# A change to a kernel

A Trainium2 kernel in Tile. Each change is traced through the code before it is run; then its result is given, and at the end why.

## The inputs

From the reference program:

~~~python
D_MODEL = 1024
BATCH = 1
SEQ = 1024
DEPTH = 1
CHUNK = 64
Q_BLOCK = 128
SB_HEADS = 16
SB_HEAD_DIM = D_MODEL // SB_HEADS
SB_WIDTH = SB_HEADS * SB_HEAD_DIM
CONV_WIDTH = D_MODEL
CONV_K = 3
N_BRANCH = 2
FFN_HIDDEN = -(-8 * D_MODEL // (3 * 256)) * 256
IN_WIDTH = 3 * SB_WIDTH + 3 * CONV_WIDTH + N_BRANCH * D_MODEL
EPS = 1e-6
kernel_name = "stickbreak_shortconv_griffin_adaln_block"
_drawn_inputs = setup_inputs
def setup_inputs(seed: int = 0) -> dict:
    key = jax.random.key(seed)
    ks = jax.random.split(key, 18)
    f32 = jnp.float32
    def nrm(k, shape, fan_in):
        return jax.random.normal(k, shape, f32) * (fan_in ** -0.5)
    def gain(k, shape):
        return 1.0 + 0.02 * jax.random.normal(k, shape, f32)
    return {
        "x": jax.random.normal(ks[0], (BATCH, SEQ, D_MODEL), f32),
        "c": jax.random.normal(ks[1], (BATCH, D_MODEL), f32),
        "ada_w": nrm(ks[2], (DEPTH, D_MODEL, 6 * D_MODEL), D_MODEL),
        "ada_b": 0.02 * jax.random.normal(ks[3], (DEPTH, 6 * D_MODEL), f32),
        "ln1_g": gain(ks[4], (DEPTH, D_MODEL)),
        "w_in": nrm(ks[5], (DEPTH, D_MODEL, IN_WIDTH), D_MODEL),
        "q_norm_g": gain(ks[6], (DEPTH, SB_HEAD_DIM)),
        "k_norm_g": gain(ks[7], (DEPTH, SB_HEAD_DIM)),
        "conv_w": nrm(ks[8], (DEPTH, CONV_K, CONV_WIDTH), CONV_K),
        "w_branch_a": nrm(ks[9], (DEPTH, SB_WIDTH, D_MODEL), SB_WIDTH),
        "w_branch_b": nrm(ks[10], (DEPTH, CONV_WIDTH, D_MODEL), CONV_WIDTH),
        "w_out": nrm(ks[11], (DEPTH, D_MODEL, D_MODEL), D_MODEL),
        "ln2_g": gain(ks[12], (DEPTH, D_MODEL)),
        "w_ffn_gate": nrm(ks[13], (DEPTH, D_MODEL, FFN_HIDDEN), D_MODEL),
        "w_ffn_up": nrm(ks[14], (DEPTH, D_MODEL, FFN_HIDDEN), D_MODEL),
        "w_ffn_down": nrm(ks[15], (DEPTH, FFN_HIDDEN, D_MODEL), FFN_HIDDEN),
    }
def setup_inputs(seed=0):
    import zlib
    import numpy as np
    out = dict(_drawn_inputs(seed))
    spreads = {}
    factors = {'ln1_g': 2.738, 'q_norm_g': 8.0, 'k_norm_g': 8.0, 'ln2_g': 5.273}
    for name, (base, spread) in spreads.items():
        noise = np.random.default_rng([zlib.crc32(name.encode()), seed]).standard_normal(out[name].shape)
        drawn = base * np.exp(spread * noise) if base else spread * noise
        out[name] = __import__('jax').numpy.asarray(drawn.astype(out[name].dtype))
    for name, factor in factors.items():
        out[name] = (out[name] * factor).astype(out[name].dtype)
    return out
~~~

## The kernel

This version passes the check below. Parts that the changes do not touch are left out, as marked.

~~~python
from contextlib import ExitStack
import numpy as np
import concourse.bass as bass
import concourse.tile as tile
from concourse import mybir
from concourse.masks import make_identity
F32 = mybir.dt.float32
F32R = mybir.dt.float32r
AF = mybir.ActivationFunctionType
ALU = mybir.AluOpType
AX = mybir.AxisListType
PSUM = bass.MemoryType.PSUM
DRAM = bass.MemoryType.DRAM
P = 128
T = 1024
D = 1024
KT = D // P
H = 16
# ... lines 19 to 23 left out
def block_kernel(tc, x, x_t, cols, ada_1, ada_2, ada_row, w_q, w_kv, w_v1, w_cg, w_a, w_b, w_o, w_g, w_u, w_d, out):
    nc = tc.nc
    st = ExitStack()
    const = st.enter_context(tc.tile_pool(name="const", bufs=1, reuse_waits="tile"))
    bigp = st.enter_context(tc.tile_pool(name="bigp", bufs=1, reuse_waits="tile"))
    drp = st.enter_context(tc.tile_pool(name="drp", bufs=1, space=DRAM))
    uid = [0]
    def nm(s):
        uid[0] += 1
        return f"{s}_{uid[0]}"
    def big():
        return bigp.tile([P, KT, 512], F32R, tag="big", bufs=4, name=nm("big"))
    wps = [None, 0]
    def open_w(name, n):
        es = ExitStack()
        wps[:] = [es.enter_context(tc.tile_pool(name=name, bufs=1, reuse_waits="tile")), n]
        return es
    def load_w(src):
        wp, bufs = wps
        raw = gw.tile([P, 1024], F32, tag="raw", bufs=GR, name=nm("raw"))
        nc.sync.dma_start(raw, src)
        hi = wp.tile([P, 1024], F32R, tag="whi", bufs=bufs, name=nm("whi"))
        lo = wp.tile([P, 1024], F32R, tag="wlo", bufs=bufs, name=nm("wlo"))
        nc.scalar.activation(hi, raw, AF.Copy)
        nc.vector.tensor_tensor(out=lo, in0=raw, in1=hi.bitcast(F32), op=ALU.subtract)
        return hi, lo
    d_q = [drp.tile([KT, P, T], F32, name=f"d_q{e}") for e in range(2)]
    d_k = [drp.tile([KT, P, T], F32, name=f"d_k{e}") for e in range(2)]
    d_v = [drp.tile([T + 1, n], F32, name=f"d_v{n}_{e}") for e, n in enumerate((512, 256, 256))]
    d_yb = [[drp.tile([P, KT, 512], F32, name=f"d_yb{e}{n}") for n in range(2)] for e in range(2)]
    d_ya = [drp.tile([P, KT, 512], F32, name=f"d_ya{n}") for n in range(2)]
    d_sga = drp.tile([KT, P, T], F32, name="d_sga")
# ... lines 56 to 63 stand in the diff
    make_identity(nc, ident)
    mk = const.tile([P, D], F32, name="mk")
    nc.gpsimd.memset(mk, 0.0)
    nc.gpsimd.affine_select(out=mk[:, D - P:], in_=mk[:, D - P:], compare_op=ALU.is_ge, fill=1.0, base=-1,
                            pattern=[[-1, P]], channel_multiplier=1)
    one = const.tile([P, 1], F32, name="one")
    nc.vector.memset(one, 1.0)
    nc.scalar.activation(one, one, AF.Sigmoid)
    sel0 = const.tile([P, 30], F32, name="sel0")
    nc.vector.memset(sel0, 0.0)
    nc.vector.memset(sel0[:DH, 14:15], 1.0)
    nc.vector.memset(sel0[DH:, 15:16], 1.0)
    sel = const.tile([P, 30], F32R, name="sel")
    nc.scalar.activation(sel, sel0, AF.Copy)
    nhalf = const.tile([P, 8], F32, name="nhalf")
    nc.vector.memset(nhalf, -0.5)
    cst = const.tile([P, 98], F32, name="cst")
    nc.scalar.dma_start(cst, cols)
    ct, ln1, ln2 = cst[:, 0:8], cst[:, 8:16], cst[:, 16:24]
    acol = cst[:, 24:56].rearrange("p (m k) -> p m k", m=4)
    cw = cst[:, 56:80].rearrange("p (k t) -> p k t", k=8)
    qgc, kgc = cst[:, 80:81], cst[:, 81:82]
# ... lines 86 to 91 stand in the diff
    def rstd_of(ss, scale, pool, w, r=None, eng=nc.gpsimd):
        m = pool.tile([P, 8], F32, tag="rs_m", bufs=3, name=nm("rs_m"))
        if r is None:
            r = pool.tile([P, 8], F32, tag="rs_r", bufs=3, name=nm("rs_r"))[:, :w]
        eng.tensor_scalar(out=m[:, :w], in0=ss, scalar1=scale, scalar2=EPS, op0=ALU.mult, op1=ALU.add)
        nc.gpsimd.tensor_tensor(out=r, in0=m[:, :w], in1=nhalf[:, :w], op=ALU.pow)
        return r
    def half_prod(ps, w, fh, fl):
        wh = w[0].rearrange("p (k m) -> p k m", k=4)
        wl = w[1].rearrange("p (k m) -> p k m", k=4)
        for k in range(4):
            nc.tensor.matmul(ps, wh[:, k, :], fh[:, k, :], start=(k == 0), stop=False)
            nc.tensor.matmul(ps, wh[:, k, :], fl[:, k, :], start=False, stop=False)
            nc.tensor.matmul(ps, wl[:, k, :], fh[:, k, :], start=False, stop=(k == 3))
    def tt(eng, out, a, b, op):
        eng.tensor_tensor(out=out, in0=a, in1=b, op=op)
    psA = ExitStack()
    pps = psA.enter_context(tc.tile_pool(name="psA", bufs=1, space=PSUM, reuse_waits="tile"))
    def ps_pj():
        return pps.tile([P, 512], F32, tag="pj", bufs=6, name=nm("pj"))
    def ps_tr():
        return pps.tile([P, 512], F32, tag="tr", bufs=2, name=nm("tr"))
    md = ps_pj()
    GR, NG, GS, GS2 = 2, 2, 4, 3
    gws = ExitStack()
    gw = gws.enter_context(tc.tile_pool(name="wpl", bufs=1, reuse_waits="tile"))
# ... lines 118 to 128 left out
    xp = sx.enter_context(tc.tile_pool(name="phx", bufs=1, side="right", reuse_waits="tile"))
    sa_ = ExitStack()
    adp = sa_.enter_context(tc.tile_pool(name="adp", bufs=1, side="right", reuse_waits="tile"))
    i0 = len(nc.cur_bb.bb.instructions)
    s1 = ExitStack()
    sp = s1.enter_context(tc.tile_pool(name="start", bufs=1, reuse_waits="tile"))
    xts = xp.tile([P, KT, T], F32, name="xts")
    def xt(k, n=None):
        ns = slice(0, T) if n is None else slice(n * 512, n * 512 + 512)
        return xts[:, k, ns]
    xqs = [bigp.tile([P, 4, D], F32, tag="big", bufs=4, name=nm("xq")) for n in range(2)]
# ... lines 140 to 155 left out
    def load_wq(qt):
        wp, bufs = wps
        raw = gw.tile([P, 1024], F32, tag="raw", bufs=GR, name=nm("raw"))
        nc.sync.dma_start(raw, w_kv[qt // 4, qt % 4])
        hi = wp.tile([P, 1024], F32R, tag="whi", bufs=bufs, name=nm("whi"))
        lo = wp.tile([P, 1024], F32R, tag="wlo", bufs=bufs, name=nm("wlo"))
# ... lines 162 to 164 left out
    def split_hi(k):
        cs = slice(k % 2 * 512, k % 2 * 512 + 512)
        nc.scalar.activation(wq[k // 2][0][:, cs], wraw[k // 2][:, cs], AF.Copy)
    def split_lo(k):
        cs = slice(k % 2 * 512, k % 2 * 512 + 512)
        hi, lo = wq[k // 2]
        nc.vector.tensor_tensor(out=lo[:, cs], in0=wraw[k // 2][:, cs], in1=hi[:, cs].bitcast(F32), op=ALU.subtract)
    def split_w(q):
        hi, lo = wq[q]
# ... lines 174 to 212 left out
    def norm_x(k, *n):
        src = xt(k, *n)
        nc.vector.scalar_tensor_tensor(out=src, in0=src, scalar=a1[:, k:k + 1],
                                       in1=rsp[n[0]] if n else rs, op0=ALU.mult, op1=ALU.mult)
    def make_hi(k, n):
        src = xt(k, n)
        nc.scalar.activation(hh[n][:, k, :], src, AF.Identity, bias=mod[:, 0, k:k + 1])
    def make_lo(k, n):
        src = xt(k, n)
        nc.vector.scalar_tensor_tensor(out=hl[n][:, k, :], in0=src, scalar=mod[:, 0, k:k + 1],
                                       in1=hh[n][:, k, :].bitcast(F32), op0=ALU.add, op1=ALU.subtract)
    def mm_tok(ps, i, w, k0, k1, parts=(0, 1, 2)):
        n, t0 = i // 4, (i % 4) * P
        for k in range(k0, k1):
            wh = w[k // 2][0][:, (k % 2) * 512:(k % 2) * 512 + 512]
            wl = w[k // 2][1][:, (k % 2) * 512:(k % 2) * 512 + 512]
            sh = hh[n][:, k, t0:t0 + P]
            sl = hl[n][:, k, t0:t0 + P]
# ... lines 231 to 278 left out
    s2 = ExitStack()
    ap = s2.enter_context(tc.tile_pool(name="pha", bufs=1, reuse_waits="tile"))
    s2b = ExitStack()
    mp = s2b.enter_context(tc.tile_pool(name="phm", bufs=1, side="right", reuse_waits="tile"))
# ... lines 283 to 309 left out
    def finish_k(ps, i, ch):
        sq = gw.tile([P, 512], F32, tag="wlo", bufs=GS, name=nm("qsq"))
        nc.scalar.activation(sq, ps, AF.Square)
        ss = ap.tile([P, 8], F32, tag="qss", bufs=3, name=nm("qss"))
# ... lines 314 to 320 left out
        tr = ps_tr()
# ... lines 322 to 324 left out
        hi, lo = hl_[:, 0], hl_[:, 1]
        nc.scalar.activation(hi, tr, AF.Identity, scale=kgc)
# ... lines 327 to 337 left out
    tails = []
# ... lines 339 to 369 left out
    ftp = ftx.enter_context(tc.tile_pool(name="phft", bufs=1, side="right", reuse_waits="tile"))
# ... lines 371 to 375 left out
    def g_raw(src):
        raw = gw.tile([P, 1024], F32, tag="raw", bufs=GR, name=nm("raw"))
        last_raw[0] = nc.sync.dma_start(raw, src)
        return raw
    last_raw = [None]
    split_at = [gw]
    def g_split(src):
        split_at.append(split_at.pop(0))
        hi, lo = (split_at[0].tile([P, 512], F32R, tag=t_, bufs=GS if split_at[0] is gw else GS2, name=nm(t_))
# ... lines 385 to 390 left out
        ps = g_bank()
# ... lines 392 to 397 left out
    pre = {}
    def first_two(g):
        sec, j = gates[g]
        raw = g_raw(w_of(sec, j))
        return g_prod(g_split(raw[:, :512]), 0), g_prod(g_split(raw[:, 512:]), 1)
    for g in range(NG):
        pre[g] = first_two(g)
# ... lines 405 to 407 left out
    def two_raw(g):
        sec, j = gates[g]
        return g_raw(w_of(sec, j)), g_raw(w_of(sec, j + 4))
    s2.close()
    sw.close()
    sg_ = ExitStack()
    gp = sg_.enter_context(tc.tile_pool(name="phg1", bufs=1, reuse_waits="tile"))
    split_at.append(gp)
# ... lines 416 to 419 left out
    def g_big():
        return gp.tile([P, T + 2], F32, tag="uu", bufs=2, name=nm("uu"))
    def mods_later():
        csb, cab = g_big()[:, :D], gp.tile([P, D], F32, tag="tr", bufs=2, name=nm("cab"))
        nad = 0
        nc.scalar.dma_start(cab, ada_row[0:1, :].broadcast_to([P, D]))
        nc.scalar.activation(csb, cab, AF.Sigmoid)
        tt(nc.vector, cab, cab, csb, ALU.mult)
        yield
        for q, sec in enumerate(SECS):
            ms = gp.tile([P, 8], F32, tag="msum", bufs=2, name=nm("msum"))
            for k in range(KT):
                tag = ("uu", "sq", "uu", "sq", "tr")[nad % 5]
                ad = g_big()[:, :D] if tag == "uu" else gp.tile([P, D], F32, tag=tag, bufs=2, name=nm("ad"))
                nad += 1
                nc.scalar.dma_start(ad, ada_2[q, k])
                nc.vector.tensor_tensor_reduce(out=ad, in0=ad, in1=cab, scale=1.0, scalar=0.0, op0=ALU.mult,
                                               op1=ALU.add, accum_out=ms[:, k:k + 1])
# ... lines 438 to 456 stand in the diff
    ml = mods_later()
    uu = []
    nss = [0, 0]
    ccs = {}
    def g_tile():
        return gp.tile([P, 512], F32, tag="t", bufs=2, name=nm("gt"))
    def put_q(c, m, n):
        sq2, hl_ = (gp.tile([P, 2, 512], F32R, tag=t_, bufs=2, name=nm("gt")) for t_ in ("sq", "tr"))
        hi, lo, sh, sl = hl_[:, 0], hl_[:, 1], sq2[:, 0], sq2[:, 1]
        nc.scalar.activation(hi, c, AF.Identity, scale=qgc)
        nc.vector.scalar_tensor_tensor(out=lo, in0=c, scalar=qgc, in1=hi.bitcast(F32), op0=ALU.mult, op1=ALU.subtract)
        nc.scalar.activation(c, c, AF.Square)
        nc.scalar.activation(sh, c, AF.Copy)
        tt(nc.vector, sl, c, sh.bitcast(F32), ALU.subtract)
        for e, t in ((0, hi), (1, lo)):
            nc.scalar.dma_start(d_q[e][m, :, n * 512:(n + 1) * 512], t.bitcast(F32))
        pmm.append((m, n, sh, sl))
    def sum_q(m, n, *sq):
        for t in sq:
            nc.tensor.matmul(ssq[n], sel[:, 14 - 2 * m:30 - 2 * m], t, start=(nss[n] == 0), stop=(nss[n] == 15))
            nss[n] += 1
    def end_q():
        ss = [g_tile()[:H] for n in range(2)]
        for n in range(2):
            nc.scalar.activation(ss[n], ssq[n], AF.Copy)
        yield
        tr = g_bank()
        for i in range(8):
            nc.tensor.transpose(tr[:, i * H:(i + 1) * H], ss[i // 4][:, i % 4 * P:(i % 4 + 1) * P], ident[:H, :H])
        ms = gp.tile([P, 8, H], F32, name="ms16")
# ... lines 487 to 516 left out
    for g, (sec, j) in enumerate(gates):
        raw, raw2 = raws
        p1, p2 = pre[g] if g in pre else (g_prod(g_split(raw[:, :512]), 0), g_prod(g_split(raw[:, 512:]), 1))
        a11, a12, a21, a22 = raw[:, :512], raw[:, 512:], raw2[:, :512], raw2[:, 512:]
        s1, s2_, s3, s4 = (gp.tile([P, 512], F32, tag=f"ws{q}", bufs=1, name=nm("ws")) for q in range(4))
# ... lines 522 to 527 left out
        c11, c21, c12, c22 = (gp.tile([P, 512], F32, tag=f"c{q}", bufs=2, name=nm("c")) for q in range(4))
# ... lines 529 to 552 left out
        p6 = g_prod(g_split(s2_), 5)
# ... lines 554 to 584 left out
    pps = psB.enter_context(tc.tile_pool(name="psB", bufs=1, space=PSUM, reuse_waits="tile"))
    fpool = ExitStack()
    fp = fpool.enter_context(tc.tile_pool(name="phf", bufs=1, reuse_waits="tile"))
    fqpool = ExitStack()
    ptp = fqpool.enter_context(tc.tile_pool(name="php", bufs=1, side="right", reuse_waits="tile"))
    fq = fqpool.enter_context(tc.tile_pool(name="phg", bufs=1, side="right", reuse_waits="tile"))
    s3 = ExitStack()
    bp = s3.enter_context(tc.tile_pool(name="phb", bufs=1, reuse_waits="tile"))
    NPT = 5
    pts = [ptp.tile([P, D], F32, name=f"pt{j}") for j in range(NPT)]
    def att_load(h):
        pr, e0 = h // 2, (h % 2) * DH
        sqt = bp.tile([P, T], F32R, tag="sq", bufs=2, name=nm("sqt"))
# ... lines 598 to 604 left out
        if h % 2 == 0:
            d, c0 = (d_v[0], pr * P) if h < 8 else (d_v[1 + (h - 8) // 4], pr % 2 * P)
# ... lines 607 to 611 left out
    def att_dv(h):
# ... lines 613 to 616 left out
        vt = vts[h] = bp.tile([P, KT, P], F32R, tag="vt", bufs=2, name=nm("vt"))
# ... lines 618 to 624 left out
    def turn_vlast(e, vl):
        tr = pps.tile([P, 512], F32, tag="tr", bufs=NTR, name=nm("tr"))
# ... lines 627 to 656 left out
    def att_trans(h, i):
        pt, off = ptof.pop((h, i)), D - (i + 1) * P
        for b0 in range(0, i + 1, 4):
            nb = min(4, i + 1 - b0)
            key = (h, i // 2, b0 // 4)
            if key not in ats:
                ats[key] = (bp.tile([P, 4, 256], F32R, tag="ath", bufs=3, name=nm("ath")),
                            bp.tile([P, 4, 256], F32R, tag="atl", bufs=3, name=nm("atl")))
            th, tl = ats[key]
            tr = pps.tile([P, 512], F32, tag="tr", bufs=NTR, name=nm("tr"))
            for j in range(nb):
                nc.tensor.transpose(tr[:, j * P:(j + 1) * P], pt[:, off + (b0 + j) * P:off + (b0 + j + 1) * P], ident)
            c0 = (i % 2) * P
            src = tr[:, :nb * P].rearrange("p (j t) -> p j t", t=P)
# ... lines 671 to 674 left out
    def att_av(h, g):
        pr, e0 = h // 2, (h % 2) * DH
        vt = vts[h]
        o = pps.tile([P, 256], F32, tag="o", bufs=1, name=nm("o"))
        for j in range(2 * g + 2):
            c0 = P if j == 2 * g + 1 else 0
# ... lines 681 to 685 left out
        for e in range(2):
            nc.scalar.activation(tmp[:, e * P:(e + 1) * P], o[:DH, e * P:(e + 1) * P], AF.Identity,
                                 bias=vlast[:, h, 2 * g + e:2 * g + e + 1])
        nc.vector.tensor_tensor(out=yv, in0=o[DH:], in1=tmp, op=ALU.add)
        hf, c0 = g // 2, (g % 2) * 256
        nc.sync.dma_start(d_ya[hf][e0:e0 + DH, pr, c0:c0 + 256], yv)
        yield (2 * g + 2) * 0.22
    NZ, NTR, NPJ, DAV, KQ = 2, 3, 2, 3, 2
# ... lines 694 to 719 left out
    def load_ch(src):
        raw = g_raw(src)
        return g_split(raw[:, :512]), g_split(raw[:, 512:])
    def mm_ch(ps, w, ah, al, k0=0, k1=KT):
        for k in range(k0, k1):
            wh, wl = (v[:, (k % 4) * P:(k % 4 + 1) * P] for v in w[k // 4])
            rh_, rl_ = (a[k] if isinstance(a, list) else a[:, k, :] for a in (ah, al))
            nc.tensor.matmul(ps, wh, rh_, start=(k == 0), stop=False)
            nc.tensor.matmul(ps, wh, rl_, start=False, stop=False)
            nc.tensor.matmul(ps, wl, rh_, start=False, stop=(k == KT - 1))
    def fillers():
        for e in range(2):
            w = []
            for j in range(2):
                with tc.issue_after(lastld[0].ins) if e else ExitStack():
                    raw = g_raw(w_v1[e, j])
                w += [g_split(raw[:, :512]), g_split(raw[:, 512:])]
            for i in range(8):
                n, t0 = i // 4, (i % 4) * P
                ps = ps_f()[:, :256]
                for k in range(KT):
                    if k == 4:
                        yield 1.3
                    wh, wl = (v[:, (k % 2) * 256:(k % 2) * 256 + 256] for v in w[k // 2])
                    sh, sl = hh[n][:, k, t0:t0 + P], hl[n][:, k, t0:t0 + P]
# ... lines 745 to 813 left out
    while True:
        with tc.high_priority():
            ca_ = next(at_, None)
        if ca_ is None:
            break
        ta += ca_
        with tc.issue_after(lastz[0].ins):
            fill(min(ta * ratio, FILL - TAIL))
    fill(FILL - TAIL)
    with tc.issue_after(lastav[0].ins):
# ... lines 824 to 843 stand in the diff
    for n in range(2):
        for k in range(KT):
            yr = fp.tile([P, 512], F32, tag="yr", bufs=2, name=nm("yr"))
            nc.sync.dma_start(yr, d_ya[n][:, k, :])
            tag, bufs = slots[n * KT + k]
            ya2 = bp.tile([P, 2, 512], F32R, tag=tag, bufs=bufs, name=nm("ya"))
            h_, l_ = ya2[:, 0], ya2[:, 1]
            nc.scalar.activation(h_, yr, AF.Copy)
            tt(nc.vector, l_, yr, h_.bitcast(F32), ALU.subtract)
            yah[n][k], yal[n][k] = h_, l_
# ... lines 854 to 860 stand in the diff
            nc.sync.dma_start(sa, d_sga[m, :, n * 512:(n + 1) * 512])
            mb = fp.tile([P, 512], F32, tag="st", bufs=3, name=nm("mb"))
            nc.sync.dma_start(mb, d_mb[m, :, n * 512:(n + 1) * 512])
            ps = ps_f()
            mm_ch(ps, w, yah[n], yal[n])
            nc.vector.tensor_tensor(out=sa, in0=ps, in1=sa, op=ALU.mult)
            nc.vector.tensor_tensor(out=sa, in0=sa, in1=mb, op=ALU.add)
            if m == 0:
                mh[n] = big()
                mlo[n] = big()
            nc.scalar.activation(mh[n][:, m, :], sa, AF.Copy)
            nc.vector.tensor_tensor(out=mlo[n][:, m, :], in0=sa, in1=mh[n][:, m, :].bitcast(F32), op=ALU.subtract)
    s3.close()
    fpool.close()
    gws.close()
    psB.close()
    psD = ExitStack()
    pps = psD.enter_context(tc.tile_pool(name="psD", bufs=1, space=PSUM, reuse_waits="tile"))
    sw = ExitStack()
# ... lines 880 to 885 stand in the diff
        raw = wp.tile([P, 1024], F32, tag="raw", bufs=3, name=nm("raw"))
        nc.sync.dma_start(raw, src)
        return raw
    def split(src):
        hi = wp.tile([P, 512], F32R, tag="whi", bufs=9, name=nm("whi"))
        lo = wp.tile([P, 512], F32R, tag="wlo", bufs=9, name=nm("wlo"))
# ... lines 892 to 1006 stand in the diff
    th, tl = big(), big()
    rh[4], rh[5], rl[4], rl[5] = th[:, 4:8], th[:, 0:4], tl[:, 4:8], tl[:, 0:4]
# ... lines 1009 to 1034 stand in the diff
        p7 = bank()
        prod(p7, split(s3), 6)
        tt(nc.vector, c22, p7, c12, ALU.add)
        tt(nc.vector, c21, p7, c21, ALU.add)
        p3 = bank()
        prod(p3, split(s4), 2)
        tt(nc.vector, c12, p3, c12, ALU.add)
        p4 = bank()
        prod(p4, split(a22), 3)
        tt(nc.vector, c21, p4, c21, ALU.add)
        return c11, c12, c21, c22
    d_f = {(q, j): drp.tile([P, 1024], F32, name=f"d_f{q}_{j}") for q in range(7) for j in range(NJ)}
    def put_f(q, j, src):
        fs = cp.tile([P, 2, 512], F32R, tag="fs", bufs=3, name=nm("fs"))
        nc.scalar.activation(fs[:, 0], src, AF.Copy)
        tt(nc.vector, fs[:, 1], src, fs[:, 0].bitcast(F32), ALU.subtract)
        (nc.gpsimd if j == NJ - 1 else nc.scalar).dma_start(d_f[q, j], fs.rearrange("p a t -> p (a t)").bitcast(F32))
    for j in range(NJ):
        gate = strassen(j, 0, w_g)
        for o in gate:
            nc.scalar.activation(o, o, AF.Silu)
        up = strassen(j, 1, w_u)
        f11, f12, f21, f22 = gate
        for o, u in zip(gate, up):
            tt(nc.vector, o, u, o, ALU.mult)
        feng = nc.vector if j == NJ - 1 else nc.gpsimd
        put_f(0, j, f11)
        put_f(1, j, f21)
        fa, fb = ct("fa", 1), ct("fb", 1)
        tt(feng, fa, f12, f22, ALU.add)
        tt(feng, fb, fa, f11, ALU.subtract)
        put_f(5, j, fb)
        put_f(4, j, fa)
        tt(feng, fb, f21, fb, ALU.subtract)
        tt(feng, fa, f11, f12, ALU.subtract)
        put_f(6, j, fa)
# ... lines 1071 to 1076 stand in the diff
    wd = [bigp.tile([P, 4, 1024], F32, tag="big", bufs=4, name=nm("wd")) for n in range(4)]
    wd = [w_[:, n, :] for w_ in wd for n in range(4)] + [e2.tile([P, 1024], F32, name=nm("wdx")) for n in range(2 * NJ - 16)]
    def get_f(q, j):
        f = e2.tile([P, 2, 512], F32R, tag="f", bufs=6, name=nm("f"))
        last_f[0] = nc.sync.dma_start(f.rearrange("p a t -> p (a t)").bitcast(F32), d_f[q, j])
        return f
    last_f = [None]
    ftiles = {}
    def load_wd(ht, ch):
        cs = slice(ch * 512, ch * 512 + 512)
        nc.sync.dma_start(wd[ht][:, cs], w_d[ht * P:(ht + 1) * P, cs])
    for ht in range(NJ):
# ... lines 1089 to 1105 stand in the diff
            f = ftiles.pop((q, j)) if (q, j) in ftiles else get_f(q, j)
            if q in (1, 2, 5):
                with tc.issue_after(last_f[0].ins):
                    load_wd(j if q == 5 else NJ + j, 0 if q == 1 else 1)
            w = split(rhs(j))
            if last and j >= NJ - 4:
                held.append((j, f, w))
                continue
            for t in ts:
                mm(t, j, f, w)
        for t in ts:
# ... lines 1117 to 1140 stand in the diff
        finish(pb[t], u2t[t], 0, t, 0)
    def r_t2(j):
        t2 = e2.tile([P, 512], F32, tag="t2", bufs=2, name=nm("t2"))
        tt(nc.vector, R1[j][:, c1], R1[j][:, c1], R0[j][:, c1], ALU.subtract)
        tt(nc.vector, t2, R1[j][:, c1], R0[j][:, c0], ALU.add)
        return t2
    def r_t1(j):
        tt(nc.vector, R0[j][:, c1], R0[j][:, c1], R0[j][:, c0], ALU.subtract)
        return R0[j][:, c1]
    def r_t3(j):
        tt(nc.vector, R0[j][:, c0], R0[j][:, c0], R1[j][:, c1], ALU.add)
        return R1[j][:, c1]
    def r_t4(j):
        tt(nc.vector, R1[j][:, c0], R1[j][:, c0], R0[j][:, c0], ALU.subtract)
        return R1[j][:, c0]
    p3 = [e2.tile([P, 512], F32, name=f"p3{t}") for t in range(4)]
    pa = [bank() for t in range(4)]
    down(pa, 2, lambda j: R1[j][:, c1])
    for t in range(4):
        nc.scalar.activation(p3[t], pa[t], AF.Copy)
    pb = [bank() for t in range(4)]
    down(pb, 5, r_t2)
    for t in range(4):
        tt(nc.vector, u2t[t], pb[t], u2t[t], ALU.add)
    pa = [bank() for t in range(4)]
    down(pa, 4, r_t1)
    for t in range(4):
        tt(nc.vector, vt[t], pa[t], u2t[t], ALU.add)
        finish(p3[t], vt[t], 0, t, 1)
    pb = [bank() for t in range(4)]
    down(pb, 6, r_t3)
    for t in range(4):
        finish(pb[t], vt[t], 1, t, 1)
        tt(nc.vector, u2t[t], pb[t], u2t[t], ALU.add)
    pa = [bank() for t in range(4)]
    pa = {t: b for t, b in zip((0, 1, 2, 3, 7), pa + [bank()])}
# ... lines 1177 to 1192 stand in the diff
    st.close()
def kernel(x, c, ada_w, ada_b, ln1_g, w_in, q_norm_g, k_norm_g, conv_w,
           w_branch_a, w_branch_b, w_out, ln2_g, w_ffn_gate, w_ffn_up, w_ffn_down):
    import concourse.bacc as bacc
    from concourse.bass_utils import run_bass_kernel_spmd
    def cc(a):
        return np.ascontiguousarray(np.asarray(a))
    def tcols(w):
        return cc(np.asarray(w).reshape(KT, P, -1, P).transpose(2, 1, 0, 3).reshape(-1, P, KT * P))
    def rows(w):
        return cc(np.asarray(w).reshape(4, 2, P, -1, 512).transpose(3, 0, 2, 1, 4).reshape(-1, 4, P, 1024))
    wi = np.asarray(w_in)[0]
    aw = np.asarray(ada_w)[0].reshape(KT, P, 6, KT, P)
    ab = np.asarray(ada_b)[0].reshape(6, D)
    col = lambda v: cc(np.asarray(v).reshape(KT, P).T)
    consts = np.concatenate([
        col(np.asarray(c)[0]), col(np.asarray(ln1_g)[0]), col(np.asarray(ln2_g)[0]),
        ab[[0, 1, 3, 4]].reshape(4 * KT, P).T,
        np.asarray(conv_w)[0].reshape(3, KT, P).transpose(2, 1, 0).reshape(P, 3 * KT),
        np.tile(np.asarray(q_norm_g)[0], 2).reshape(P, 1), np.tile(np.asarray(k_norm_g)[0], 2).reshape(P, 1),
        ab[[2, 5]].reshape(2 * KT, P).T], axis=1)
    arrays = {
        "cols": cc(consts),
        "x": cc(np.asarray(x)[0]),
        "x_t": cc(np.asarray(x)[0].T.reshape(KT, P, T)),
        "ada_1": cc(aw[:, :, :2].transpose(3, 4, 2, 0, 1).reshape(KT, P, 2, D)),
        "ada_2": cc(aw[:, :, SECS].transpose(2, 3, 4, 0, 1).reshape(4, KT, P, D)),
        "ada_row": cc(np.asarray(c)),
        "w_q": tcols(wi[:, :D]),
        "w_kv": rows(np.concatenate([wi[:, 2 * D:2 * D + 512], wi[:, D:2 * D]], axis=1)),
        "w_v1": cc(wi[:, 2 * D + 512:3 * D].reshape(2, 4, P, 2, 256).transpose(3, 0, 2, 1, 4).reshape(2, 2, P, 1024)),
# ... lines 1224 to 1230 stand in the diff
    }
    nc = bacc.Bacc("TRN2", target_bir_lowering=False, num_devices=1)
# ... lines 1233 to 1240 stand in the diff
~~~

## The check

Each version is built for the chip and then run in the instruction-level simulator with its race detector on. The run must end, and the outputs must be finite and agree with the reference within bounds. A version can fail by a data race, a semaphore race, a deadlock, NaN or inf, wrong values, a read of memory that it has not written, or a refusal by the build. The simulator fills memory that was never written with NaN and refuses most reads of bytes that still belong to an earlier tile. Tile gives a tile its slot at its first write; tiles of one tag take their slots in the order in which the code first writes them, while other ready work may be reordered; a deadlock over slots is found when the kernel is built. The race detector takes semaphore waits and drains, with what follows from them, as order. Queue order serves between TensorE's matmuls and transposes, except in the row-tile case below; on another engine it does not order a compute instruction's write after an earlier compute instruction's read, whatever the distance. It also counts as data races, when nothing orders them, two engines on one PSUM bank and 32-partition quadrant, reads included; two matmuls from different row tiles of one tiling mode into one bank and quadrant; and two Pool instructions in which different Q7 cores both read or both write the same 16 partitions, the cores being counted from each operand's start partition. A wait on an engine's compute instruction covers its earlier compute instructions. Most reads of SBUF or PSUM bytes last written under another tensor's name are refused, padding included.

## Change 1, to the kernel above

~~~diff
--- before.py
+++ after.py
@@ -56,8 +56,7 @@
     d_sgb = drp.tile([KT, P, T], F32, name="d_sgb")
     d_y = drp.tile([KT, P, T], F32, name="d_y")
     d_mb = drp.tile([KT, P, T], F32, name="d_mb")
-    d_g = [drp.tile([P, D], F32, name=f"d_g{e}") for e in range(2)]
-    d_x1 = drp.tile([KT, P, D], F32, name="d_x1")
+    d_x1 = drp.tile([KT, P, T], F32, name="d_x1")
     d_t = {q: drp.tile([P, 2, 4, 512], F32, name=f"d_t{q}") for q in (6, 3, 5, 4)}
     d_h = [drp.tile([P, 4, 512], F32, name=f"d_h{e}") for e in range(2)]
     ident = const.tile([P, P], F32, name="dm")
@@ -86,6 +85,9 @@
     gcol = cst[:, 82:98].rearrange("p (m k) -> p m k", m=2)
     nc.vector.tensor_scalar(out=qgc, in0=qgc, scalar1=0.125, scalar2=None, op0=ALU.mult)
     mod = const.tile([P, 4, 8], F32, name="mod")
+    gmod = const.tile([P, 2, 8], F32, name="gmod")
+    onec = const.tile([P, 1], F32, name="onec")
+    nc.vector.memset(onec, 1.0)
     rqs = ExitStack()
     rqp = rqs.enter_context(tc.tile_pool(name="rqp", bufs=1, side="right", reuse_waits="tile"))
     rq = rqp.tile([P, 2, 8, H], F32, name="rq")
@@ -438,19 +440,8 @@
                 yield
             if sec in (3, 4):
                 tt(nc.vector, mod[:, sec - 1], ms, acol[:, sec - 1], ALU.add)
-                continue
-            e = 0 if sec == 2 else 1
-            tt(nc.vector, ms, ms, gcol[:, e], ALU.add)
-            yield
-            gb_ = g_big()[:, :D]
-            for n in range(2):
-                ps = g_ss()
-                for i in range(4):
-                    nc.tensor.matmul(ps[:, i * P:(i + 1) * P], ms[:, 4 * n + i:4 * n + i + 1].broadcast_to([P, P]), ident,
-                                     start=True, stop=True)
-                nc.scalar.activation(gb_[:, n * 512:(n + 1) * 512], ps, AF.Copy)
-            nc.scalar.dma_start(d_g[e], gb_)
-            yield
+            else:
+                tt(nc.vector, gmod[:, sec // 3], ms, gcol[:, sec // 3], ALU.add)
     def g_ss():
         return ps_tr()
     ssq = [g_ss()[:H] for n in range(2)]
@@ -824,20 +815,24 @@
         for _ in fl:
             pass
     fqpool.close()
+    rqs.close()
+    scp = ExitStack()
+    cpa = scp.enter_context(tc.tile_pool(name="phca", bufs=1, side="right", reuse_waits="tile"))
     swx = ExitStack()
     wx = swx.enter_context(tc.tile_pool(name="wpx", bufs=1, side="right", reuse_waits="tile"))
-    w_pre = []
-    def preload_wo():
-        for j in range(2):
-            raw = wx.tile([P, 1024], F32, tag="raw", bufs=1, name=nm("raw"))
-            cn = 1024 - 512 * j
-            nc.sync.dma_start(raw[:, :cn], w_o[0, j, :, :cn])
-            for k in range(2 - j):
-                hi = wx.tile([P, 512], F32R, tag="whi", bufs=3, name=nm("whi"))
-                lo = wx.tile([P, 512], F32R, tag="wlo", bufs=3, name=nm("wlo"))
-                nc.scalar.activation(hi, raw[:, k * 512:(k + 1) * 512], AF.Copy)
-                nc.vector.tensor_tensor(out=lo, in0=raw[:, k * 512:(k + 1) * 512], in1=hi.bitcast(F32), op=ALU.subtract)
-                w_pre.append((hi, lo))
+    wo = []
+    def load_wo(m):
+        raw = wx.tile([P, 1024], F32, tag="raw", bufs=1, name=nm("raw"))
+        nc.sync.dma_start(raw, w_o[m])
+        return raw
+    def split_wo(raw, pool, bufs):
+        for c in range(2):
+            hi = pool.tile([P, 512], F32R, tag="whi", bufs=bufs, name=nm("whi"))
+            lo = pool.tile([P, 512], F32R, tag="wlo", bufs=bufs, name=nm("wlo"))
+            src = raw[:, c * 512:(c + 1) * 512]
+            nc.scalar.activation(hi, src, AF.Copy)
+            tt(nc.vector, lo, src, hi.bitcast(F32), ALU.subtract)
+            wo.append((hi, lo))
     slots = [("va", 1), ("vb", 1), ("skl", 2), ("sq", 2), ("skh", 2), ("vt", 2), ("skl", 2), ("sq", 2), ("skh", 2),
              ("ath", 3), ("atl", 3), ("ath", 3), ("atl", 3), ("ath", 3), ("atl", 3), ("vt", 2)]
     yah, yal = ([[None] * KT for n in range(2)] for e in range(2))
@@ -854,7 +849,7 @@
     mh, mlo = [None] * 2, [None] * 2
     for m in range(KT):
         if m == KT - 1:
-            preload_wo()
+            split_wo(load_wo(0), wx, 2)
         w = load_ch(w_a[m])
         for n in range(2):
             sa = fp.tile([P, 512], F32, tag="sgi", bufs=2, name=nm("sgi"))
@@ -880,6 +875,8 @@
     wp = sw.enter_context(tc.tile_pool(name="wpd", bufs=1, reuse_waits="tile"))
     s6 = ExitStack()
     dp = s6.enter_context(tc.tile_pool(name="phd", bufs=1, reuse_waits="tile"))
+    s5 = ExitStack()
+    hp = s5.enter_context(tc.tile_pool(name="phh", bufs=1, side="right", reuse_waits="tile"))
     def bank():
         return pps.tile([P, 512], F32, tag="e", bufs=8, name=nm("e"))
     def load_raw(src):
@@ -892,115 +889,88 @@
         nc.scalar.activation(hi, src, AF.Copy)
         nc.vector.tensor_tensor(out=lo, in0=src, in1=hi.bitcast(F32), op=ALU.subtract)
         return hi, lo
-    g1b = dp.tile([P, D], F32, name="g1b")
-    nc.scalar.dma_start(g1b, d_g[0])
+    def tail_raw(m):
+        raw = wp.tile([P, 1024], F32, tag="raw", bufs=3, name=nm("raw"))
+        nc.sync.dma_start(raw, w_o[m])
+        return raw
     a2 = const.tile([P, 8], F32, name="a2")
     nc.vector.scalar_tensor_tensor(out=a2, in0=mod[:, 3, :], scalar=1.0, in1=ln2, op0=ALU.add, op1=ALU.mult)
-    def split_big(dh, dl, src):
-        for k in range(0, src.shape[1], 2):
-            nc.scalar.activation(dh[:, k:k + 2], src[:, k:k + 2], AF.Copy)
-            tt(nc.vector, dl[:, k:k + 2], src[:, k:k + 2], dh[:, k:k + 2].bitcast(F32), ALU.subtract)
-    def norm2_tail(i, xn):
-        n, t0 = i // 4, (i % 4) * P
-        for g in range(2):
-            tr = bank()
-            for j in range(4):
-                nc.tensor.transpose(tr[:, j * P:(j + 1) * P], xn[:, (4 * g + j) * P:(4 * g + j + 1) * P], ident)
-            for j in range(4):
-                k = 4 * g + j
-                o, s = h2b[g][n][:, j, t0:t0 + P], tr[:, j * P:(j + 1) * P]
-                if j % 2:
-                    nc.vector.tensor_scalar(out=o, in0=s, scalar1=a2[:, k:k + 1], scalar2=mod[:, 2, k:k + 1],
-                                            op0=ALU.mult, op1=ALU.add)
-                else:
-                    nc.scalar.activation(o, s, AF.Identity, scale=a2[:, k:k + 1], bias=mod[:, 2, k:k + 1])
-        if n:
-            b = lambda e, m: h2b[e][m][:, :, t0:t0 + P]
-            nc.gpsimd.tensor_tensor(out=b(0, 1), in0=b(0, 1), in1=b(0, 0), op=ALU.subtract)
-            nc.gpsimd.tensor_tensor(out=t2f[:, :, t0:t0 + P], in0=b(1, 1), in1=b(0, 1), op=ALU.subtract)
-    tails = []
-    for ch in range(2):
-        w = [] if ch else list(w_pre)
-        for j in range(len(w) // 2, 4):
-            raw = load_raw(w_o[ch, j])
-            w += [split(raw[:, c * 512:(c + 1) * 512]) for c in range(len(w) % 2, 2)]
-        if ch == 1:
-            swx.close()
-            rqs.close()
-            s5 = ExitStack()
-            hp = s5.enter_context(tc.tile_pool(name="phh", bufs=1, side="right", reuse_waits="tile"))
-            h2t = {q: hp.tile([P, 4, 512], F32, name=f"h2b{q}") for q in ("01", "11", "t2", "00", "10")}
-            h2b = [[h2t[f"{e}{n}"] for n in range(2)] for e in range(2)]
-            t2f = h2t["t2"]
-        cs = slice(ch * 512, ch * 512 + 512)
-        for i in range(8):
-            n, t0 = i // 4, (i % 4) * P
-            xi = dp.tile([P, 512], F32, tag="xr", bufs=3, name=nm("xr"))
-            nc.scalar.dma_start(xi, x[i * P:(i + 1) * P, cs])
-            ps = bank()
-            for k in range(KT):
-                nc.tensor.matmul(ps, mh[n][:, k, t0:t0 + P], w[k][0], start=(k == 0), stop=False)
-                nc.tensor.matmul(ps, mh[n][:, k, t0:t0 + P], w[k][1], start=False, stop=False)
-                nc.tensor.matmul(ps, mlo[n][:, k, t0:t0 + P], w[k][0], start=False, stop=(k == KT - 1))
-            tm = dp.tile([P, 512], F32, tag="tm", bufs=2, name=nm("tm"))
-            nc.vector.tensor_tensor(out=tm, in0=ps, in1=g1b[:, cs], op=ALU.mult)
-            if ch == 0:
-                nc.vector.tensor_tensor(out=tm, in0=tm, in1=xi, op=ALU.add)
-                nc.scalar.dma_start(d_x1[i, :, cs], tm)
-                continue
-            x1 = dp.tile([P, D], F32, tag="x1", bufs=2, name=nm("x1"))
-            nc.scalar.dma_start(x1[:, :512], d_x1[i, :, :512])
-            nc.vector.tensor_tensor(out=x1[:, cs], in0=tm, in1=xi, op=ALU.add)
-            nc.scalar.dma_start(d_x1[i, :, cs], x1[:, cs])
-            ss = dp.tile([P, 1], F32, tag="ss", bufs=3, name=nm("ss"))
-            xn = dp.tile([P, D], F32, tag="xn", bufs=2, name=nm("xn"))
-            nc.scalar.activation(xn, x1, AF.Square, accum_out=ss)
-            r = rstd_of(ss, 1.0 / D, dp, 1)
-            nc.scalar.activation(xn, x1, AF.Copy, scale=r[:, 0:1])
-            if tails:
-                norm2_tail(*tails.pop())
-            tails.append((i, xn))
-            if i == 4:
-                bh, bl = big(), big()
-            if i == 5:
-                for e in range(2):
-                    split_big(bh[:, 4 * e:4 * e + 4], bl[:, 4 * e:4 * e + 4], h2b[e][0])
+    dsh2 = const.tile([P, 4], F32, name="dsh2")
+    tt(nc.vector, dsh2, mod[:, 2, 4:8], mod[:, 2, 0:4], ALU.subtract)
+    xb = [[hp.tile([P, 4, 512], F32, name=f"xb{e}{n}") for n in range(2)] for e in range(2)]
+    acc = [None, None]
+    def wo_tile(m, n):
+        xi = dp.tile([P, 512], F32, tag="xr", bufs=2, name=nm("xr"))
+        ns = slice(n * 512, n * 512 + 512)
+        nc.scalar.dma_start(xi, x_t[m, :, ns])
+        ps = bank()
+        mm_ch(ps, wo[2 * m:2 * m + 2], mh[n], mlo[n])
+        x1 = xb[m // 4][n][:, m % 4, :]
+        nc.vector.scalar_tensor_tensor(out=x1, in0=ps, scalar=gmod[:, 0, m:m + 1], in1=xi, op0=ALU.mult, op1=ALU.add)
+        nc.scalar.dma_start(d_x1[m, :, ns], x1)
+        if m == 0:
+            acc[n] = dp.tile([P, 512], F32, tag="acc", bufs=2, name=nm("acc"))
+            nc.scalar.activation(acc[n], x1, AF.Square)
+            return
+        sq = dp.tile([P, 512], F32, tag="sq", bufs=2, name=nm("sq"))
+        nc.scalar.activation(sq, x1, AF.Square)
+        if m < KT - 1:
+            tt(nc.gpsimd, acc[n], acc[n], sq, ALU.add)
+            return
+        ss = bank()
+        for i in range(4):
+            nc.tensor.matmul(ss[:, i:i + 1], acc[n][:, i * P:(i + 1) * P], onec, start=True, stop=False)
+            nc.tensor.matmul(ss[:, i:i + 1], sq[:, i * P:(i + 1) * P], onec, start=False, stop=True)
+        r = rstd_of(ss[:, :4], 1.0 / D, dp, 4, eng=nc.vector)
+        rb = bank()
+        for i in range(4):
+            nc.tensor.matmul(rb[:, i * P:(i + 1) * P], r[:, i:i + 1].broadcast_to([P, P]), ident, start=True, stop=True)
+        return rb
+    def norm2(m, n, rb):
+        x1 = xb[m // 4][n][:, m % 4, :]
+        nc.vector.scalar_tensor_tensor(out=x1, in0=x1, scalar=a2[:, m:m + 1], in1=rb, op0=ALU.mult, op1=ALU.mult)
+        return x1
+    def split_b(hi, lo, m, x1):
+        nc.scalar.activation(hi, x1, AF.Identity, bias=mod[:, 2, m:m + 1])
+        nc.vector.scalar_tensor_tensor(out=lo, in0=x1, scalar=mod[:, 2, m:m + 1], in1=hi.bitcast(F32), op0=ALU.add,
+                                       op1=ALU.subtract)
+    for m in range(KT):
+        if m:
+            if m < 7:
+                raw = tail_raw(m)
+                wo += [split(raw[:, c * 512:(c + 1) * 512]) for c in range(2)] if m < 5 else []
+                if m >= 5:
+                    split_wo(raw, dp, 6)
+            else:
+                split_wo(tail_raw(m), dp, 6)
+        rb = wo_tile(m, 0)
+    bh, bl = big(), big()
     rh = [bh[:, 0:4], bh[:, 4:8], None, None, None, None, None]
     rl = [bl[:, 0:4], bl[:, 4:8], None, None, None, None, None]
     NJ = NH // 2
     def prod(ps, w, q):
         half_prod(ps, w, rh[q], rl[q])
-    pre = {}
-    for key, src in (((0, 0), w_g), ((0, 1), w_u), ((1, 0), w_g)):
-        raw = load_raw(src[key[0]])
-        ps = bank()
-        prod(ps, split(raw[:, :512]), 0)
-        p2 = bank()
+    def load_pair(j, src):
+        return load_raw(src[j]), load_raw(src[j + NJ])
+    for m in range(KT):
+        rb1 = wo_tile(m, 1)
+        split_b(bh[:, m], bl[:, m], m, norm2(m, 0, rb))
+    PRE = [(0, 0), (0, 1), (1, 0)]
+    held, pre = {}, {}
+    def ctile(tag, pool=None):
+        return (pool or cp).tile([P, 512], F32, tag=tag, bufs=1, name=nm(tag))
+    for g, (j, e) in enumerate(PRE):
+        raw = load_raw((w_g, w_u)[e][j])
+        p1, p2 = bank(), bank()
+        prod(p1, split(raw[:, :512]), 0)
         prod(p2, split(raw[:, 512:]), 1)
-        if tails:
-            norm2_tail(*tails.pop())
-        pre[key] = (ps, p2)
-    def wsum(j, e, src, eng):
-        raw = load_raw(src[j])
-        a11, a12 = raw[:, :512], raw[:, 512:]
-        if (j, e) in pre:
-            p1, p2 = pre[j, e]
+        if g < 2:
+            c11, c21 = ctile(f"c0{e}", cpa), ctile(f"c1{e}", cpa)
+            nc.scalar.activation(c21, p1, AF.Copy)
+            tt(nc.vector, c11, p2, c21, ALU.add)
+            pre[j, e] = (c11, c21)
         else:
-            p1, p2 = bank(), bank()
-            prod(p1, split(a11), 0)
-            prod(p2, split(a12), 1)
-        raw2 = load_raw(src[j + NJ])
-        a21, a22 = raw2[:, :512], raw2[:, 512:]
-        if (j, e) == (0, 0):
-            s1, s2, s3, s4 = a21, wp.tile([P, 512], F32, name="s2"), a11, a12
-        else:
-            s1, s2, s3, s4 = (cp.tile([P, 512], F32, tag=f"ws{q}", bufs=1, name=nm("ws")) for q in range(4))
-        tt(eng, s3, a11, a21, ALU.subtract)
-        tt(eng, s2, a22, s3, ALU.subtract)
-        tt(eng, s1, a21, a22, ALU.add)
-        tt(eng, s4, a12, s2, ALU.subtract)
-        return p1, p2, s1, s2, s3, s4, a22
-    first = wsum(0, 0, w_g, nc.vector)
+            pre[j, e] = (p1, p2)
     s6.close()
     s6 = ExitStack()
     ep = s6.enter_context(tc.tile_pool(name="phe", bufs=1, reuse_waits="tile"))
@@ -1009,26 +979,58 @@
     for q in (6, 2, 3):
         rh[q] = ep.tile([P, 4, 512], F32R, name=f"rh{q}")
         rl[q] = ep.tile([P, 4, 512], F32R, name=f"rl{q}")
-    split_big(rh[5], rl[5], t2f)
-    split_big(rh[4], rl[4], h2b[0][1])
-    nc.gpsimd.tensor_tensor(out=h2b[0][0], in0=t2f, in1=h2b[0][0], op=ALU.subtract)
-    split_big(rh[2], rl[2], h2b[1][1])
-    split_big(rh[6], rl[6], h2b[0][0])
-    nc.vector.tensor_tensor(out=h2b[1][0], in0=h2b[1][0], in1=t2f, op=ALU.subtract)
-    split_big(rh[3], rl[3], h2b[1][0])
+    def split_f(q, j, x1):
+        nc.scalar.activation(rh[q][:, j], x1, AF.Copy)
+        tt(nc.vector, rl[q][:, j], x1, rh[q][:, j].bitcast(F32), ALU.subtract)
+    for j in range(4):
+        split_b(rh[2][:, j], rl[2][:, j], 4 + j, norm2(4 + j, 1, rb1))
+    stt = nc.vector.scalar_tensor_tensor
+    xs = lambda e, n, j: xb[e][n][:, j]
+    for j in range(4):
+        b01 = norm2(j, 1, rb1)
+        stt(out=xs(1, 1, j), in0=xs(1, 1, j), scalar=dsh2[:, j:j + 1], in1=b01, op0=ALU.add, op1=ALU.subtract)
+        tt(nc.gpsimd, b01, b01, xs(0, 0, j), ALU.subtract)
+        stt(out=xs(0, 0, j), in0=xs(0, 0, j), scalar=mod[:, 2, j:j + 1], in1=xs(1, 1, j), op0=ALU.add, op1=ALU.add)
+        split_f(5, j, xs(0, 0, j))
+    for j in range(4):
+        split_f(4, j, xs(0, 1, j))
+    for j in range(4):
+        split_f(6, j, xs(1, 1, j))
+    for j in range(4):
+        stt(out=xs(1, 0, j), in0=xs(1, 0, j), scalar=mod[:, 2, 4 + j:5 + j], in1=xs(0, 0, j), op0=ALU.add, op1=ALU.subtract)
+        split_f(3, j, xs(1, 0, j))
     s5.close()
+    swx.close()
     s7 = ExitStack()
     cp = s7.enter_context(tc.tile_pool(name="phc2", bufs=1, side="right", reuse_waits="tile"))
     def ct(tag, bufs):
         return cp.tile([P, 512], F32, tag=tag, bufs=bufs, name=nm(tag))
     def strassen(j, e, src):
-        p1, p2, s1, s2, s3, s4, a22 = first if (j, e) == (0, 0) else wsum(j, e, src, nc.gpsimd)
-        c11, c21, c12, c22 = (ct(f"c{q}{e}", 1) for q in range(4))
-        nc.scalar.activation(c11, p1, AF.Copy)
+        raw = load_raw(src[j])
+        a11, a12 = raw[:, :512], raw[:, 512:]
+        if (j, e) in pre and j == 0:
+            c11, c21 = pre[j, e]
+        else:
+            if (j, e) in pre:
+                p1, p2 = pre[j, e]
+            else:
+                p1, p2 = bank(), bank()
+                prod(p1, split(a11), 0)
+                prod(p2, split(a12), 1)
+            c11, c21 = (ctile(f"c{q}{e}", cpa) for q in range(2))
+            nc.scalar.activation(c21, p1, AF.Copy)
+            tt(nc.vector, c11, p2, c21, ALU.add)
+        raw2 = load_raw(src[j + NJ])
+        a21, a22 = raw2[:, :512], raw2[:, 512:]
+        s1, s2, s3, s4 = (ct(f"ws{q}", 1) for q in range(4))
+        tt(nc.gpsimd, s3, a11, a21, ALU.subtract)
+        tt(nc.gpsimd, s2, a22, s3, ALU.subtract)
+        tt(nc.gpsimd, s1, a21, a22, ALU.add)
+        tt(nc.gpsimd, s4, a12, s2, ALU.subtract)
+        c12, c22 = ct(f"c2{e}", 1), ct(f"c3{e}", 1)
         p6 = bank()
         prod(p6, split(s2), 5)
-        tt(nc.vector, c21, p6, c11, ALU.add)
-        tt(nc.vector, c11, p2, c11, ALU.add)
+        tt(nc.vector, c21, p6, c21, ALU.add)
         p5 = bank()
         prod(p5, split(s1), 4)
         tt(nc.vector, c12, p5, c21, ALU.add)
@@ -1071,6 +1073,7 @@
         put_f(2, j, fb)
         put_f(3, j, f22)
     s7.close()
+    scp.close()
     s6.close()
     s8 = ExitStack()
     e2 = s8.enter_context(tc.tile_pool(name="phe2", bufs=1, reuse_waits="tile"))
@@ -1089,17 +1092,16 @@
         load_wd(ht, 0)
         if ht < 7:
             ftiles[0, ht] = get_f(0, ht)
-    g2b = e2.tile([P, D], F32, name="g2b")
     u2t = [e2.tile([P, 512], F32, name=f"u2t{t}") for t in range(4)]
     vt = [e2.tile([P, 512], F32, name=f"vt{t}") for t in range(4)]
     def down(ps, q, rhs, last=False):
         def mm(t, j, f, w):
-            sh, sl = f[:, 0, t % 4 * P:(t % 4 + 1) * P], f[:, 1, t % 4 * P:(t % 4 + 1) * P]
             c = slice(0, 512) if len(ps) == 4 or t < 3 else slice(t // 4 * 256, t // 4 * 256 + 256)
             o = ps[t][:, :c.stop - c.start]
-            nc.tensor.matmul(o, sh, w[0][:, c], start=(j == 0), stop=False)
-            nc.tensor.matmul(o, sh, w[1][:, c], start=False, stop=False)
-            nc.tensor.matmul(o, sl, w[0][:, c], start=False, stop=(j == NJ - 1))
+            wh, wl = (v[:, t % 4 * P:(t % 4 + 1) * P] for v in w)
+            nc.tensor.matmul(o, wh, f[:, 0, c], start=(j == 0), stop=False)
+            nc.tensor.matmul(o, wh, f[:, 1, c], start=False, stop=False)
+            nc.tensor.matmul(o, wl, f[:, 0, c], start=False, stop=(j == NJ - 1))
         ts = range(4) if len(ps) == 4 else (0, 1, 2, 3, 7)
         held = []
         for j in range(NJ):
@@ -1117,24 +1119,21 @@
             for j, f, w in held:
                 mm(t, j, f, w)
     def finish(src, add, n, t, ch):
-        cs = slice(ch * 512, ch * 512 + 512)
-        i = 4 * n + t
+        ns = slice(n * 512, n * 512 + 512)
+        i = 4 * ch + t
         xo = e2.tile([P, 512], F32, tag="xo", bufs=2, name=nm("xo"))
         with tc.issue_after(last_f[0].ins):
-            nc.sync.dma_start(xo, d_x1[i, :, cs])
+            nc.sync.dma_start(xo, d_x1[i, :, ns])
         o = e2.tile([P, 512], F32, tag="o", bufs=2, name=nm("o"))
         tt(nc.vector, o, src, add, ALU.add)
-        tt(nc.vector, o, o, g2b[:, cs], ALU.mult)
-        tt(nc.gpsimd, o, o, xo, ALU.add)
-        nc.sync.dma_start(out[i * P:(i + 1) * P, cs], o)
+        nc.vector.scalar_tensor_tensor(out=o, in0=o, scalar=gmod[:, 1, i:i + 1], in1=xo, op0=ALU.mult, op1=ALU.add)
+        nc.sync.dma_start(out[i * P:(i + 1) * P, ns], o)
     R0, R1 = wd[:NJ], wd[NJ:]
     c0, c1 = slice(0, 512), slice(512, 1024)
     pa = [bank() for t in range(4)]
     down(pa, 0, lambda j: R0[j][:, c0])
     for t in range(4):
         nc.scalar.activation(u2t[t], pa[t], AF.Copy)
-    with tc.issue_after(last_f[0].ins):
-        nc.sync.dma_start(g2b, d_g[1])
     pb = [bank() for t in range(4)]
     down(pb, 1, lambda j: R1[j][:, c0])
     for t in range(4):
@@ -1177,16 +1176,15 @@
     for t in range(4):
         xo = e2.tile([P, 512], F32, tag="xo", bufs=2, name=nm("xo"))
         with tc.issue_after(last_f[0].ins):
-            nc.sync.dma_start(xo, d_x1[4 + t, :, :512])
-        tt(nc.gpsimd, u2t[t], u2t[t], g2b[:, :512], ALU.mult)
-        tt(nc.gpsimd, u2t[t], u2t[t], xo, ALU.add)
+            nc.sync.dma_start(xo, d_x1[t, :, 512:])
+        nc.vector.scalar_tensor_tensor(out=u2t[t], in0=u2t[t], scalar=gmod[:, 1, t:t + 1], in1=xo, op0=ALU.mult, op1=ALU.add)
     down(pa, 3, r_t4, last=True)
     for t in range(4):
         for e, c, ps in ((nc.sync, slice(0, 256), pa[3]), (nc.scalar, slice(256, 512), pa[7])) if t == 3 else (
                 (nc.sync, slice(0, 512), pa[t]),):
-            tt(nc.vector, vt[t][:, c], ps[:, :c.stop - c.start], g2b[:, c], ALU.mult)
-            tt(nc.vector, vt[t][:, c], vt[t][:, c], u2t[t][:, c], ALU.add)
-            e.dma_start(out[(4 + t) * P:(5 + t) * P, c], vt[t][:, c])
+            nc.vector.scalar_tensor_tensor(out=vt[t][:, c], in0=ps[:, :c.stop - c.start], scalar=gmod[:, 1, t:t + 1],
+                                           in1=u2t[t][:, c], op0=ALU.mult, op1=ALU.add)
+            e.dma_start(out[t * P:(t + 1) * P, 512 + c.start:512 + c.stop], vt[t][:, c])
     s8.close()
     sw.close()
     psD.close()
@@ -1224,7 +1222,7 @@
         "w_cg": tcols(wi[:, 3 * D:]).reshape(5, KT, P, 1024),
         "w_a": tcols(np.asarray(w_branch_a)[0]),
         "w_b": tcols(np.asarray(w_branch_b)[0]),
-        "w_o": rows(np.asarray(w_out)[0]),
+        "w_o": tcols(np.asarray(w_out)[0]),
         "w_g": tcols(np.asarray(w_ffn_gate)[0]),
         "w_u": tcols(np.asarray(w_ffn_up)[0]),
         "w_d": cc(np.asarray(w_ffn_down)[0]),
@@ -1233,8 +1231,8 @@
     aps = {}
     for n, a in arrays.items():
         aps[n] = nc.dram_tensor(n, a.shape, mybir.dt.from_np(a.dtype), kind="ExternalInput").ap()
-    aps["out"] = nc.dram_tensor("out", (T, D), F32, kind="ExternalOutput").ap()
+    aps["out"] = nc.dram_tensor("out", (D, T), F32, kind="ExternalOutput").ap()
     with tile.TileContext(nc, schedule_with_timeline_sim=True) as tc:
         block_kernel(tc, **aps)
     r = run_bass_kernel_spmd(nc, [arrays], core_ids=[0])
-    return r.results[0]["out"].reshape(1, T, D)
+    return r.results[0]["out"].T.reshape(1, T, D)
~~~

### Trace

1. Hunks in order.
- DRAM: `d_g` goes; `d_x1` becomes `[KT, P, T]`, feature-major.
- const: `gmod` [P,2,8] and `onec` [P,1] added.
- `mods_later`: the gate broadcast (matmuls, `g_ss`, `d_g` store) becomes one add into `gmod`.
- After `fqpool`: `rqs` closes early; right-side pools `phca`, then `wpx` (tags raw 1, whi 2, wlo 2).
- m == 7 of the branch loop: `split_wo(load_wo(0), wx, 2)`.
- Right-side `phh` opens with `dp`, above `wpx`.
- Output projection is feature-major: `wo_tile`, `norm2`, `split_b`, `xb`, `dsh2`, and `PRE` products into `cpa` tiles.
- `ep` phase: `split_f` and the T combinations; only afterwards `s5.close()` and `swx.close()`.
- `strassen`: c11/c21 live in `cpa`, c12/c22 in `cp`; `scp.close()` added.
- Down projection: operands swapped; `g2b` replaced by `gmod[:, 1, i]`.
- Host: `w_o` by `tcols`; `out` is (D, T), transposed on return.

2. `gmod`. `sec // 3` gives 0 for sec 2 and 1 for sec 5, matching `gcol`, built from `ab[[2, 5]]`. `ms[:, k]` on partition p is output feature k*128+p, the column form that `gmod[:, 0, m:m + 1]` needs. The generator now yields fewer times; the lines that drive it are left out, so nothing is concluded from them.

3. Weight layout. `tcols(w_out)[m]` is [P, 1024], with block k equal to rows k*128.. and columns m*128... `split_wo` and `split` cut it into two 512-wide halves, and `mm_ch` reads `w[k // 4]` at `(k % 4) * P`. For k = 0, 4, 7 that is half 0 block 0, half 1 block 0, half 1 block 3. Moving `mh[n][:, k, :]` has feature block k on partitions, so `ps` is [feature of m, token]. Correct.

4. Do the `wo` slots last? All 16 pairs are read again for n = 1. m = 0 sits in `wx` (2 of 2), m = 1..4 in `wp` (8 of 9), m = 5..7 in `dp` (6 of 6). Nobody rewrites a slot before `wo_tile(7, 1)`; the PRE splits come later. No deadlock there.

5. `big` has 4 slots, held by `mh` and `mlo` for both n. `bh, bl` are first written in the n = 1 loop, after `wo_tile(7, 0)`, the last reader of `mh[0]` and `mlo[0]`. `th, tl` follow the last reader of `mh[1]`. That closes too.

6. PSUM, 8 banks. `rb` is held through the n = 1 loop beside ps/ss/rb1. Then `rb1` plus six PRE banks make seven, and (0,0) and (0,1) are drained by their copies into `cpa`. Afterwards (1,0) holds two, leaving six for `strassen`. In `ss`, each column i runs start then stop back to back; the PSUM page of the Trainium skill says a starting matmul clears bits of the whole bank, not data, so finished columns survive and the open column's bit was just set. Good.

7. Legality. `scalar_tensor_tensor` takes `ps` or `rb` as its only PSUM tensor. In `rstd_of`, `eng=nc.vector` reads PSUM, and the Pool `pow` sees only SBUF `m` and `nhalf`. The Pool add of `acc` and `sq` is all SBUF. `onec` is memset before use. No illegal operand.

8. Norm algebra. acc holds m = 0..6 and `sq` m = 7, so `ss` is the full sum of squares. `rb` with `ident` broadcasts r along tokens. With N for unshifted values: `xs(1,1)` = N22 + dsh − N12 = B22 − B12; `b01` − N11 = B12 − B11; `xs(0,0)` = B11 + T3 = T2; `rh[3]` = B21 − T2. These equal the old rh[6], rh[4], rh[5], rh[3]. `c21 = p1; c11 = p2 + c21; c21 = p6 + c21` keeps the old sums. The values hold.

9. Pool nesting. Right side: cpa, wx, hp; closed hp, wx; then cp above cpa; closed cp, cpa. The nesting is legal. But `swx.close()` stands after the `ep` section. Does everything fit while `ep`, `hp`, `wx` and `cpa` are open together? This needs bytes per partition.

10. Sizes.
- `bigp`: [P,8,512] fp32 is 16,384 × 4 = 65,536.
- `wpd`: raw 3 × 4,096 = 12,288; whi and wlo 9 × 2,048 each = 36,864; total 49,152.
- `ep`: rh and rl for q in (6, 2, 3), six tiles of 8,192 = 49,152.
- `hp`: four `xb` tiles of 8,192 = 32,768.
- `wx`: 4,096 + 2 × 2,048 + 2 × 2,048 = 12,288.
- `cpa`: c00, c10, c01, c11 = 4 × 2,048 = 8,192.

Sum: 217,088 before const. Printed const tiles add `mk` 4,096, `dm` 512, `cst` 416 and about 600 of small ones: about 5,600. Total about 222,700.

11. The limit. The SBUF page of the Trainium skill gives 224 KiB active less 16 KiB of DMA scratch, about 208 KiB = 212,992. The new phase exceeds that by about 9.7 KB, and by 4 KB without const. Is 208 KiB really the bound here? In the old code the same moment held 65,536 + 51,200 (wpd with `s2`) + 49,152 + 40,960 (five h2b tiles) = 206,848, plus about 5,500 const: about 212,350, just under. There `swx.close()` came before `phh` opened, so `wx` was not counted. The old `strassen` phase (`cp` 40,960) also makes 206,848, and so does the old e2 phase: wdx 24,576, f 24,576, u2t, vt and p3 24,576, xo, o and t2 12,288, g2b 4,096, together 90,112, with 65,536 and 51,200. Three phases fitted to one figure agree with that bound.

12. Can the dead part of `wx` be given away? Its last read is `wo_tile(0, 1)`, before `ep` opens, but the pool is still open and `hp` sits above it on the right side. `reuse_waits="tile"` concerns waits; nothing printed gives an open pool's bytes to another. `cpa` is live, holding the (0,0) and (0,1) products. Neither region can be shared.

13. The `dp` phase for comparison: 65,536 + 49,152 + `dp` (xr, acc, sq 12,288; whi and wlo 24,576; rs 192 = 37,056) + 32,768 + 12,288 + 8,192 = 204,992, plus about 5,600 const = about 210,600. That fits with about 2.4 KB to spare. The excess arises only when `ep`, 12 KB larger than `dp`, replaces it.

14. Down projection. With w stationary and f moving, `ps` is [feature, token]. The split bank for t = 3 and 7 now cuts token columns, and the final stores use `512 + c.start`. `d_x1[i, :, ns]` matches. `gmod[:, 1, i]` with i = 4*ch + t is the right feature block. Clean.

15. Weighing. Order, slots and values close on the printed lines. The space total in the `ep` phase does not: about 217.5 KiB against 208 KiB, met at build time before anything runs. The remaining doubt is whether the builder places pools more cleverly than nested stacks. The forecast is a refusal for lack of SBUF space.

Verdict before the run: the build refuses it (chance of passing: 12 in 100).

### Result

The version was refused by the build.

~~~text
ValueError: Not enough space for pool "phe" with 48 kb per partition, max_allocated=0 in MemoryType.SB. There was 38.28125 kb per partition left
  Pool allocated at kernel.py:976
  line 1236, in kernel: block_kernel(tc, **aps)
  line 1191, in block_kernel: st.close()
~~~

## Trying a fix

Steps 9 to 11 found this: `phe` asks for 48 KiB where 38.28125 are left, because `swx.close()` follows `ep` and `wx` lies under `hp`. A repair must free 9.72 KiB; `cpa` has four 2 KiB tags idle until PRE, which can carry block 0's four split tiles.

~~~diff
--- before.py
+++ after.py
@@ -828,6 +828,7 @@
     def split_wo(raw, pool, bufs):
         for c in range(2):
-            hi = pool.tile([P, 512], F32R, tag="whi", bufs=bufs, name=nm("whi"))
-            lo = pool.tile([P, 512], F32R, tag="wlo", bufs=bufs, name=nm("wlo"))
+            th_, tl_ = (f"c0{c}", f"c1{c}") if pool is cpa else ("whi", "wlo")
+            hi = pool.tile([P, 512], F32R, tag=th_, bufs=bufs, name=nm("whi"))
+            lo = pool.tile([P, 512], F32R, tag=tl_, bufs=bufs, name=nm("wlo"))
             src = raw[:, c * 512:(c + 1) * 512]
             nc.scalar.activation(hi, src, AF.Copy)
@@ -850,5 +851,5 @@
     for m in range(KT):
         if m == KT - 1:
-            split_wo(load_wo(0), wx, 2)
+            split_wo(load_wo(0), cpa, 1)
         w = load_ch(w_a[m])
         for n in range(2):
@@ -876,4 +877,5 @@
     s6 = ExitStack()
     dp = s6.enter_context(tc.tile_pool(name="phd", bufs=1, reuse_waits="tile"))
+    swx.close()
     s5 = ExitStack()
     hp = s5.enter_context(tc.tile_pool(name="phh", bufs=1, side="right", reuse_waits="tile"))
@@ -1001,5 +1003,4 @@
         split_f(3, j, xs(1, 0, j))
     s5.close()
-    swx.close()
     s7 = ExitStack()
     cp = s7.enter_context(tc.tile_pool(name="phc2", bufs=1, side="right", reuse_waits="tile"))
~~~

`wx` keeps only its raw tile and closes before `hp` opens, so `phe` finds 38.28 + 12 = 50.28 KiB for its 48. `cp` needs 32 KiB, as much as `hp` gave back. The `c00` to `c11` tiles of PRE are first written after `wo_tile(0, 1)` in the code, so their slots come free without a cycle. The risk is a second fault that the refusal hid, in order or in left-out lines. Chance of passing: 77 in 100.

The patched version passed the check.

The pass confirms that 12 KiB freed before `ep` opens is enough, and that `cpa` can carry block 0 until PRE; the patched version was not run on a chip. The patch cures the fault and keeps the feature-major change whole. It gives up some freedom: the first products in `cpa` and the first tiles of `hp` now wait for earlier users of their bytes. `wx` still takes 4 KiB for its raw tile; staging block 0 through `g_raw` would be another place.

## Why change 1 failed

The rule is capacity: a pool holds its bytes from its opening until its close, whoever last read it, and all pools open together must fit in what SBUF leaves usable. The build reports the breach; the SBUF page of the Trainium skill gives the roughly 208 KiB that the sum has to stay under. Before the change `swx.close()` stood ahead of the opening of `phh`, so `wx` was never counted beside `hp` and `ep`.

On a chip. The build refuses this version, so no program exists and nothing reaches a chip.

The trace in hindsight. The forecast was right. Steps 9 to 11 decided it. The predicted excess of about 9,700 bytes is close to the reported shortfall of 9,952 bytes.

The result settles the doubt in step 15 about cleverer placement: the builder gave `phe` no bytes from the dead `wx`, as step 12 expected of an open pool. Step 12 looked only at the `ep` phase, where `cpa` is live; before the first products are written its region is free to be used, and the patched version uses it then. The refusal also supports the bound that step 11 tested on three earlier phases. The message's remainder puts const at 5,856 bytes if that bound is exact, so step 10's "about 5,600" was close; part of const may lie in left-out lines.

The refused build said nothing of slots, order or values. The pass of the patched version now bears out the rest of the change under the check, the fewer yields that step 2 left open included.

To carry over. When a change moves a pool's close later, or opens or enlarges a pool on either side, add up in bytes every pool open when each later pool is opened, counting the pool until its close and not until its last reader.
